# A change to a kernel

A Trainium2 kernel in raw Bass. Each change is traced through the code before it is run; then its result is given, and at the end why.

## The inputs

From the reference program:

~~~python
D_MODEL = 1024
BATCH = 1
SEQ = 256
DEPTH = 2
N_MIXERS = 2
HEAD_DIM = 64
FOX_HEADS = D_MODEL // HEAD_DIM
DIL_HEADS = D_MODEL // HEAD_DIM
DIL_CONFIGS = ((128, 1), (512, 4), (2048, 16))
N_DIL_GROUPS = len(DIL_CONFIGS)
ROPE_THETA = 500000.0
ROPE_DIM = HEAD_DIM // 4
D_FF = 2816
Q_BLOCK = 128
EPS = 1e-6
MACARON_WEIGHT = 0.5
N_SUBLAYERS = 3
N_FOX_LAYERS = (DEPTH + 1) // 2
N_DIL_LAYERS = DEPTH // 2
FOX_IN = 3 * FOX_HEADS * HEAD_DIM + FOX_HEADS
DIL_IN = N_DIL_GROUPS * 3 * DIL_HEADS * HEAD_DIM
GRID_W = 64
NA_HEADS = 8
NA_HEAD_DIM = 64
NA_WIN_ROWS = 8
NA_WIN_COLS = 16
NA_W = NA_HEADS * NA_HEAD_DIM
RET_HEADS = 4
RET_QK_DIM = 128
RET_V_DIM = 256
RET_CHUNK = 128
RET_QK_W = RET_HEADS * RET_QK_DIM
RET_V_W = RET_HEADS * RET_V_DIM
ROPE_BASE = 10000.0
IN_SIZES = (NA_W, NA_W, NA_W, RET_QK_W, RET_QK_W, RET_V_W, RET_V_W, D_MODEL, D_MODEL)
IN_SPLITS = tuple(int(s) for s in np.cumsum(IN_SIZES)[:-1])
D_IN = int(sum(IN_SIZES))
CONV_W = 3
def setup_inputs(seed=0):
    out = dict(first_inputs(seed))
    for name, value in second_inputs(seed + 1).items():
        if name != "x":
            out[name + "_2"] = value
    return out
def setup_inputs(seed=0):
    import zlib
    import numpy as np
    out = dict(_drawn_inputs(seed))
    spreads = {}
    factors = {'mod_b': 5.387,
     'norm_g': 8.0,
     'fox_q_g': 8.0,
     'fox_k_g': 8.0,
     'dil_q_g': 8.0,
     'dil_k_g': 8.0,
     'na_rpb_2': 64.0,
     'ret_decay_f_2': 25.376,
     'ret_decay_b_2': 25.632,
     'w_branch_a_2': 3.574,
     'conv_b_2': 8.0}
    for name, (base, spread) in spreads.items():
        noise = np.random.default_rng([zlib.crc32(name.encode()), seed]).standard_normal(out[name].shape)
        drawn = base * np.exp(spread * noise) if base else spread * noise
        out[name] = __import__('jax').numpy.asarray(drawn.astype(out[name].dtype))
    for name, factor in factors.items():
        out[name] = (out[name] * factor).astype(out[name].dtype)
    return out
~~~

## The kernel

This version passes the check below. Parts that the changes do not touch are left out, as marked.

~~~python
import math
from contextlib import ExitStack
import concourse.bass as bass
from concourse import mybir
F32 = mybir.dt.float32
F32R = mybir.dt.float32r
I32 = mybir.dt.int32
ALU = mybir.AluOpType
ACT = mybir.ActivationFunctionType
AX = mybir.AxisListType
P = 128
T = 256
D = 1024
NC = D // P
F = 2816
FB = F // P
RAW = 6
CONV = 3
# ... lines 19 to 21 left out
G0, G1, G2, G3, D0, D1, D2, D3 = range(8)
# ... lines 23 to 36 left out
class Plan:
    def __init__(self, a):
        self.a = a
        self.steps = []
# ... lines 41 to 47 left out
        self.free = [None] * 8
# ... lines 49 to 61 left out
    def ev(self, engine, name, n=1):
        self.count[name] = self.count.get(name, 0) + n
        tok = (name, self.count[name])
        self.recent[engine] = tok
        return tok
    def add(self, kind, **kw):
        kw["kind"] = kind
        self.steps.append(kw)
        return kw
# ... lines 71 to 79 left out
    def piece_unit(self, w, c0, kind="w", nk=NC):
        for k0 in range(0, nk, 4):
            self.piece(kind, [((4, 512), 0, 512, self.view(w, k0, k0 + 4, c0, c0 + 512))])
    def piece_pair(self, w0, a0, w1, a1):
        for k0 in (0, 4):
# ... lines 85 to 87 left out
        use = self.use
# ... lines 89 to 100 left out
        pc = self.pieces[self.next_dma]
        slot = self.next_dma % RAW
# ... lines 103 to 108 left out
        pc = self.pieces[self.next_conv]
# ... lines 110 to 114 left out
        hi, lo = self.ev("act", "w_hi"), self.ev("dve", "w_lo")
# ... lines 116 to 138 left out
    def feature(self, src, need, nk=NC, banks=None, tail=None):
        b0, b1 = banks or self.next_pair()
        bank_free = [self.free[b0], self.free[b1]]
        for k0 in range(0, nk, 4):
            n = min(4, nk - k0)
            end = tail and k0 + 4 >= nk
            pc = self.take(2 if end else CONV)
            kw = dict(src=src, b0=b0, b1=b1, k0=k0, n=n, nk=nk, c=pc["c"], w_lo=pc["w_lo"],
                      need=[need(k0 + kk) for kk in range(n)], bank_free=bank_free if k0 == 0 else [])
# ... lines 148 to 157 left out
            self.add("feature", **kw)
            self.used(pc, tok)
            self.run_beside()
# ... lines 161 to 173 stand in the diff
        self.x_read = tok
        self.run_turns()
        return b0, b1, tok
    def need_x(self, kc):
        return self.x_split[kc]
    def mod_unit(self, i, u, bank, ahead=CONV):
        bank_free = self.free[bank]
        for h in range(2):
            pc = self.take(ahead)
# ... lines 183 to 186 left out
        row = self.ev("act", "mod_row")
        self.add("mod_row", bank=bank, mod_mm=tok, row_free=self.mod_row_free)
        self.free[bank] = row
        self.mod_turns.append(lambda: self.mod_turn(i, u, bank, row))
    def mod_turn(self, i, u, bank, row):
        bank_free = self.free[bank]
        turned = self.ev("pe", "mod_turned")
# ... lines 194 to 197 left out
        self.free[bank] = col
        tok = s["mod_bias"] = self.ev("dve", "mod_col")
# ... lines 200 to 205 left out
        tok = self.ev("act", "square")
# ... lines 207 to 209 left out
        tok = self.ev("pe", "stat")
# ... lines 211 to 218 left out
        rec = self.ev("dve", "recip")
        self.add("rstd", stat=stat, eps=eps, src=src, diag=diag, summed=summed, sqrt=sq)
        self.free[src] = diag
# ... lines 222 to 224 left out
        rows = self.ev("pe", "rows")
# ... lines 226 to 228 left out
        rows = self.rstd(stat, 0, between=between)
# ... lines 230 to 249 left out
        self.free[G1] = t1
# ... lines 251 to 253 left out
        hi = self.ev("act", "split_hi")
        lo = self.ev("dve", "split_lo")
# ... lines 256 to 265 left out
        hi, lo = self.ev("act", "h_hi"), self.ev("dve", "h_lo")
# ... lines 267 to 270 left out
        b0, b1, tok = self.feature("x", self.need_x)
        s = q % 2
        ta = self.ev("act", "gate_act")
        td = self.ev("dve", "hidden")
        self.add("gateup", s=s, b0=b0, b1=b1, piece=tok, e_free=self.e_free[s], gate_act=ta)
        self.free[b0], self.free[b1] = ta, td
        self.hidden_split(q, s, 1, td)
    def down(self, q, tail=None):
        bank_free = []
# ... lines 280 to 283 left out
        pc = self.take(2 if end else CONV)
        kw = dict(q=q, c=pc["c"], w_lo=pc["w_lo"], bank_free=bank_free, need=[self.h_ready[2 * q], self.h_ready[2 * q + 1]])
# ... lines 286 to 307 left out
    def out_unit(self, u, src, need, tail=None):
# ... lines 309 to 313 left out
        first = [True]
# ... lines 315 to 321 left out
        self.feature(src, need, banks=(D2, D3), tail=on_bank)
        tail.flush(0)
# ... lines 324 to 353 stand in the diff
            self.add("exp", name=name, j=j, n=rec[j][1], biased=rec[j][0])
            rec[j][0] = tok
        def weigh(j):
            tr, td = self.ev("dve", "weighed"), self.ev("dve", "weighed")
            self.add("weigh", name=name, j=j, n=rec[j][1], expd=rec[j][0], recip=tr)
# ... lines 359 to 372 stand in the diff
            tok, te = self.ev("pe", "turned"), self.ev("act", "pt")
            self.add("turn_pair", name=name, p=p, n=n, weighed=[rec[2 * p][0], rec[2 * p + 1][0]], bank_free=self.free[D2],
                     turned=tok, pt_free=list(self.pt_free))
            self.free[D2] = te
# ... lines 377 to 379 left out
        def values(p):
            c, qt = p // 2, p % 2
            bank = D3 if compact else G2 + c % 2
            kl = rec[2 * p][2]
# ... lines 384 to 389 left out
        def step_of(p):
# ... lines 391 to 404 left out
            if after:
                after(p)
        if compact:
            return [lambda p=p: step_of(p) for p in range(10)]
# ... lines 409 to 418 stand in the diff
    def emit_keep(self, name, res):
        def emit(c, bank, tok):
            res[c] = self.ev("act", "kept")
            self.add("o_keep", name=name, c=c, bank=bank, value=tok)
            self.free[bank] = res[c]
        return emit
    def mix_attention(self, hh, name, compact, **kw):
        if hh == 0:
            self.o_ready = [None] * 4
            self.beside.extend(self.attention(name, lambda qt: P * (qt + 1), self.at, self.emit_keep(name, self.o_ready),
                                              compact=compact, **kw))
            return
# ... lines 431 to 437 stand in the diff
        t3, t4, t5 = self.ev("dve", "hn_rec"), self.ev("dve", "hn_mul"), self.ev("dve", "hn_out")
        t6 = None
        if turned:
# ... lines 441 to 444 left out
        self.free[b0] = self.free[b1] = t4
        out = t7 if turned else t5
        self.turns.append(lambda: self.head_turn(name, out, dst, 1.0))
    def head_turn(self, name, after, dst, scale):
        tk = self.ev("pe", "head_turn")
        te = self.ev("act", "head_kept")
        self.add("head_turn", name=name, after=after, dst=dst, scale=scale, bank_free=[self.free[D0], self.free[D1]], head_turn=tk)
        self.free[D0] = self.free[D1] = te
        self.tm_free = tk
        self.at.append(te)
    def keep_v(self, b0, b1, tok, name, c0=0):
        t = self.ev("act", "v_kept")
        self.add("keep_v", name=name, b0=b0, b1=b1, piece=tok, c0=c0)
        self.free[b0] = self.free[b1] = t
# ... lines 459 to 463 left out
    def turn_split(self, after, banks):
        bank_free = [self.free[b] for b in banks]
        turns = [self.ev("pe", "y_turn") for _ in range(8)]
        self.add("y_turn", after=after, banks=banks, bank_free=bank_free)
        res = []
        for j in range(4):
            hi, lo = self.ev("act", "split_hi"), self.ev("dve", "split_lo")
# ... lines 471 to 475 left out
    def __init__(self, plan, update, mode, lag=2):
        self.plan, self.update, self.mode, self.lag = plan, update, mode, lag
        self.queue = []
        self.tok = None
# ... lines 480 to 503 left out
class Program(Plan):
    def fox_begin(self):
        self.barrier()
        self.at = []
# ... lines 508 to 513 left out
    def fox_f(self):
        b, _ = self.next_pair()
        pc = self.take()
        tok = self.ev("pe", "piece")
        acts = [self.ev("act", "forget") for _ in range(4)]
# ... lines 519 to 522 left out
        self.free[b] = acts[0]
# ... lines 524 to 527 left out
        b0, b1, tok = self.token(self.need_x)
# ... lines 529 to 540 left out
        self.at = []
# ... lines 542 to 545 left out
        self.gain = self.ev("dve", "gain")
        self.add("dil_gain", late=self.late)
# ... lines 548 to 561 stand in the diff
    def rope_tables(self):
        sin = [self.ev("act", "rope_sin") for _ in range(2)][-1]
        self.rope_set = self.ev("pool", "rope_set")
        self.add("rope_tables", angles=self.rope_pool, rope_sin=sin)
    def layer_norm(self, i, j, nxt, stat):
# ... lines 567 to 575 left out
        self.free[G0] = self.x_ready[-1]
        rows = self.rstd(tk, 1, G1, G0)
        self.pair = 0
        pend = []
        def low(m, hi):
            lo = self.ev("dve", "x_lo")
            self.add("ln_lo", m=m, x_hi=hi, x=self.x_ready[m])
            self.x_split[m] = [hi, lo]
        for m in range(NC):
# ... lines 585 to 587 left out
            hi = self.ev("act", "x_hi") if nxt else None
# ... lines 589 to 597 left out
        self.free[G0] = t1
# ... lines 599 to 602 left out
        self.at = []
        self.nat = []
        self.bias_ready = [None] * 4
# ... lines 606 to 612 left out
        self.add(what, i=i)
# ... lines 614 to 616 left out
        tok = ("late_in", self.count["late_in"])
        self.bias_ready[c] = self.ev("pool", "na_bias")
        self.add("na_bias", i=i, c=c, late=tok, after=after)
    def na_in(self, u):
        b0, b1, tok = self.feature("x", self.need_x) if u < 2 else self.token(self.need_x)
        t = self.ev("act", "na_kept")
        self.add("na_keep", u=u, b0=b0, b1=b1, piece=tok)
        self.free[b0] = self.free[b1] = t
# ... lines 625 to 631 stand in the diff
            if p in (1, 3):
                self.na_bias(i, p // 2 + 2, self.recent["dve"])
        self.beside.extend(lambda p=p: with_bias(p) for p in range(len(steps)))
# ... lines 635 to 652 left out
    def ret_in(self, u):
        b0, b1, tok = self.token(self.need_x)
        if u < 2:
            r = [(self.ev("dve", "rot_a"), self.ev("dve", "rot_b")) for _ in range(2)]
            self.add("rotate", u=u, b0=b0, b1=b1, piece=tok, late=self.late, tm_free=self.tm_free, decay=self.decay_ready,
                     turned=[x[0] for x in r])
# ... lines 659 to 667 left out
    def ret(self, h):
        b = D0 + h % 2
        tok, tp = self.ev("pe", "ret_s"), self.ev("dve", "ret_p")
        self.add("ret", h=h, b=b, ready=list(self.at), bank_free=self.free[b], ret_s=tok, decay=self.decay_ready,
                 pt_free=self.pt_free[h % 2])
        self.free[b] = tp
# ... lines 674 to 676 left out
        tok = self.ev("pe", "ret_o")
# ... lines 678 to 683 left out
        self.free[bo] = nrm
# ... lines 685 to 690 left out
        b0, b1, tok = self.feature("x", self.need_x)
        t = self.ev("act", "gate_sig")
        self.add("gate", u=u, b=b, b0=b0, piece=tok)
        self.free[b0] = self.free[b1] = self.sig[b][u] = t
# ... lines 695 to 701 left out
        self.free[b0] = self.free[b1] = self.sig[b][u] = t
# ... lines 703 to 710 left out
        hi, lo = self.ev("act", "p_hi"), self.ev("dve", "p_lo")
# ... lines 712 to 715 left out
        b0, b1, tok = self.feature("x", self.need_x)
        self.ple = self.ev("act", "ple_sig")
        self.add("plegate", b0=b0, piece=tok, ple_free=self.ple_free)
        self.free[b0] = self.free[b1] = self.ple
    def pleproj(self, u):
        b0, b1, tok = self.feature("p", lambda kc: self.p_split, nk=2)
# ... lines 722 to 725 left out
        self.free[b0] = self.free[b1] = t
# ... lines 727 to 730 left out
        b0, b1, tok = self.feature("x", self.need_x)
        s = q % 2
        res = []
# ... lines 734 to 740 left out
        ta, td = self.ev("act", "conv_gelu"), self.ev("dve", "gated")
# ... lines 742 to 744 left out
        steps = []
# ... lines 746 to 961 left out
        self.eng, self.sem, self.seen = eng, sem, {}
    def wait_ge(self, tok):
        if tok is not None:
            name, value = tok
            if self.seen.get(name, 0) < value:
                self.eng.wait_ge(self.sem[name], value)
                self.seen[name] = value
def build(nc, a, out):
    root = ExitStack()
    with root:
        plan = Program(a)
        plan.lay_out()
        sem = {n: root.enter_context(nc.semaphore(n)) for n in SEMAPHORES}
# ... lines 975 to 979 left out
        def named(name, shape, dt=F32, ctx=root):
            name_of[0] = name
            return sb(shape, dt, ctx)
# ... lines 983 to 986 left out
        xhi = named("xhi", [P, NC, T], F32R)
        xlo = named("xlo", [P, NC, T], F32R)
# ... lines 989 to 1000 left out
        ng = named("ng", [P, 6, NC])
# ... lines 1002 to 1008 left out
        ps = root.enter_context(nc.psum_tensor("ps", [P, 8, 512], F32))
        def scratch(c, n):
            return dict(S=named("S", [P, 4, n], F32, c), PT=named("PT", [P, 2, n], F32, c), nm=named("nm", [P, 16], F32, c), rs=named("rs", [P, 16], F32, c), ri=named("ri", [P, 16], F32, c))
# ... lines 1012 to 1021 left out
        qkv = {}
        attn = {}
# ... lines 1024 to 1037 left out
        with ExitStack() as c:
            for g in range(3):
                qkv["dil", "q", g] = named("dqT", [P, 4, T], F32, c)
                qkv["dil", "k", g] = named("dkT", [P, 4, T], F32, c)
                qkv["dil", "v", g] = named("dv", [P, 2, 512], F32, c)
            dil_tm = named("dtm", [P, 2, 512], F32, c)
# ... lines 1044 to 1052 stand in the diff
            sg = named("sg", [P, 2, 2, 1024], F32, c)
            with ExitStack() as r:
                ret_v = named("rv", [P, 2, 1024], F32, r)
# ... lines 1056 to 1075 left out
        acts = {"x": (xhi, xlo), "m": (mhi, mlo), "ya": (yahi, yalo), "p": (phi, plo)}
        outs = {("fox", 0): fox_o, ("fox", 1): fox_o, ("dil", 0): dil_o, ("dil", 1): dil_o}
# ... lines 1078 to 1081 left out
        def groups(name):
            kind, hh = name
            every = range(3) if kind == "dil" else (hh,)
            return [tuple(qkv[kind, n, g] for n in "qkv") for g in every]
        def two(b0):
            return ps[:, b0:b0 + 2, :].rearrange("p b n -> p (b n)")
        def dblk(m):
# ... lines 1089 to 1094 stand in the diff
            q = Queue(nc.sync, sem)
            nc.sync.dma_start(ccol[:, :], a["c"]).then_inc(sem["c_in"], 16)
            nc.sync.dma_start(modb[:, :, :], a["mod_b"]).then_inc(sem["mod_in"], 16)
            nc.sync.dma_start(ng[:, :, :], a["norm_g"]).then_inc(sem["mod_in"], 16)
            for pc in plan.pieces:
                q.wait_ge(pc["slot_free"])
                for shape, c0, c1, src in pc["srcs"]:
                    v = raw[:, pc["slot"], 0:pc["n"]].rearrange("p (k n) -> p k n", k=shape[0])[:, :, c0:c1]
                    nc.sync.dma_start(v, src).then_inc(sem[pc["landed"][0]], 16)
# ... lines 1104 to 1108 left out
        def pe_program():
            q = Queue(nc.tensor, sem)
            def mm(o, lhs, rhs, start, stop):
                return nc.tensor.matmul(o, lhs, rhs, start=start, stop=stop, skip_group_check=True)
            def triple(o, w, v, h, l, first, final):
                mm(o, w, h, first, False)
                mm(o, v, h, False, False)
                return mm(o, w, l, False, final)
# ... lines 1117 to 1122 stand in the diff
                    ah, al = acts[s["src"]]
                    for t in s["bank_free"]:
                        q.wait_ge(t)
                    q.wait_ge(s["w_lo"])
                    vh, vl = weights(s["c"], s["n"], 512)
                    def place(m):
                        return ps[:, s["b0"] if m < 2 else s["b1"], (m % 2) * T:(m % 2 + 1) * T]
                    if k == "feature":
                        for kk in range(s["n"]):
                            kc = s["k0"] + kk
                            q.wait_ge(s["need"][kk][0])
# ... lines 1134 to 1137 left out
                            q.wait_ge(s["need"][kk][1])
                            for m in range(4):
                                ins = mm(place(m), vh[:, kk, m * P:(m + 1) * P], al[:, kc, :], False, kc == s["nk"] - 1)
                    else:
                        for kk in range(s["n"]):
                            q.wait_ge(s["need"][kk][0])
                            q.wait_ge(s["need"][kk][1])
                        for kk in range(s["n"]):
                            kc = s["k0"] + kk
# ... lines 1147 to 1150 left out
                elif k == "token":
                    for t in s["bank_free"]:
                        q.wait_ge(t)
                    q.wait_ge(s["w_lo"])
                    vh, vl = weights(s["c"], 4, 512)
                    for kk in range(4):
# ... lines 1157 to 1168 stand in the diff
                    for t in s["bank_free"]:
                        q.wait_ge(t)
                    q.wait_ge(s["w_lo"])
                    vh, vl = weights(s["c"], 2, 1024)
                    def block(kk, m):
                        kc = 2 * s["q"] + kk
                        return triple(dblk(m), vh[:, kk, m * P:(m + 1) * P], vl[:, kk, m * P:(m + 1) * P], hhi[:, kc, :],
                                      hlo[:, kc, :], kc == 0 and m % 2 == 0, kc == FB - 1)
                    if k == "down":
                        for kk in range(2):
                            q.wait_ge(s["need"][kk][0])
                            q.wait_ge(s["need"][kk][1])
                            for m in range(NC):
                                ins = block(kk, m)
                    else:
                        for kk in range(2):
                            q.wait_ge(s["need"][kk][0])
                            q.wait_ge(s["need"][kk][1])
# ... lines 1187 to 1204 left out
                        ins = nc.tensor.transpose(ps[:, s["bank"], m * P:(m + 1) * P], mrow[:, m * P:(m + 1) * P], ident[:, :])
# ... lines 1206 to 1213 left out
                elif k == "rows":
# ... lines 1215 to 1220 left out
                    ins.then_inc(sem["rows"])
                elif k == "fox_f":
                    q.wait_ge(s["bank_free"])
                    q.wait_ge(s["w_lo"])
                    vh, vl = weights(s["c"], NC, 16)
                    for kc in range(NC):
                        q.wait_ge(s["need"][kc][0])
                        q.wait_ge(s["need"][kc][1])
# ... lines 1229 to 1233 left out
                elif k == "scores":
                    q.wait_ge(("ident_in", 16))
                    for t in s["ready"]:
                        q.wait_ge(t)
                    for t in s["bank_free"]:
# ... lines 1239 to 1248 stand in the diff
                            ins = mm(ps[:, s["banks"][w], 0:kl], ident[:, h:h + 1].to_broadcast([P, P]), cumT[:, 0:kl], False, True)
# ... lines 1250 to 1260 stand in the diff
                    for t in s["weighed"]:
                        q.wait_ge(t)
                    q.wait_ge(s["bank_free"])
                    w = attn[s["name"][0]]
# ... lines 1265 to 1269 left out
                    ins.then_inc(sem["turned"])
                elif k == "values":
# ... lines 1272 to 1274 left out
                    q.wait_ge(s["ready"])
# ... lines 1276 to 1288 stand in the diff
                    for t in s["bank_free"]:
                        q.wait_ge(t)
                    for c in range(4):
                        for t in range(2):
                            ins = nc.tensor.transpose(ps[:, D0 + c // 2, (c % 2) * T + t * P:(c % 2) * T + (t + 1) * P],
# ... lines 1294 to 1300 left out
                            ins = nc.tensor.transpose(ps[:, s["banks"][c // 2], (c % 2) * T + t * P:(c % 2) * T + (t + 1) * P],
                                                      ret_g[:, t, c * P:(c + 1) * P], ident[:, :])
                        ins.then_inc(sem["y_turn"])
                elif k == "ret":
# ... lines 1305 to 1308 left out
                    qT, kT = qkv["ret", "q", 0], qkv["ret", "k", 0]
# ... lines 1310 to 1321 left out
        def act_program():
            q = Queue(nc.scalar, sem)
            def act(o, i, func, **kw):
                return nc.scalar.activation(o, i, func, **kw)
# ... lines 1326 to 1330 left out
            for s in plan.steps:
# ... lines 1332 to 1345 left out
                    act(mrow[:, :], ps[:, s["bank"], :], ACT.Copy).then_inc(sem["mod_row"])
# ... lines 1347 to 1353 left out
                elif k == "norm":
# ... lines 1355 to 1359 left out
                    c0 = 3 * s["s"] * NC
# ... lines 1361 to 1363 left out
                elif k == "ln":
# ... lines 1365 to 1368 left out
                    if s["nxt"]:
                        q.wait_ge(s["x_read"])
                        act(xhi[:, m, :], x[:, m, :], ACT.Identity, scale=g, bias=b).then_inc(sem["x_hi"])
                    act(x[:, m, :], x[:, m, :], ACT.Identity, scale=g, bias=b).then_inc(sem["x_hi"])
                elif k == "split":
                    q.wait_ge(s["after"])
                    q.wait_ge(s["x_read"])
                    src = x if s["src"] == "x" else outs[s["src"]]
                    act(xhi[:, s["m"], :], src[:, s["m"], :], ACT.Copy).then_inc(sem["split_hi"])
# ... lines 1378 to 1381 left out
                elif k == "hidden":
                    q.wait_ge(s["after"])
                    act(flat(hhi, 2 * s["q"], 2 * s["q"] + 2), e2[:, s["s"], :], ACT.Copy).then_inc(sem["h_hi"])
                elif k == "exp":
                    w, j = attn[s["name"][0]], s["j"]
                    q.wait_ge(s["biased"])
                    sv = w["S"][:, j % 4, 0:s["n"]]
                    act(sv, sv, ACT.Exp, bias=w["nm"][:, j:j + 1], scale=-1.0, accum_out=w["rs"][:, j:j + 1]).then_inc(sem["expd"])
# ... lines 1390 to 1396 stand in the diff
                    for t in s["pt_free"]:
                        q.wait_ge(t)
                    act(attn[s["name"][0]]["PT"][:, :, 0:s["n"]],
# ... lines 1400 to 1409 stand in the diff
                        q.wait_ge(t)
                    q.wait_ge(s["piece"])
                    q.wait_ge(s["tm_free"])
                    act(tm[:, :, :], ps[:, s["b0"]:s["b0"] + 2, :], ACT.Square).then_inc(sem["hn_sq"])
                    q.wait_ge(s["hn_sum"])
# ... lines 1415 to 1426 stand in the diff
                    q.wait_ge(s["late"])
                    act(z, ps[0:16, s["b"], 0:T], ACT.Identity, bias=bf[:, 0:1]).then_inc(sem["forget"])
                    q.wait_ge(s["acts"][0])
                    act(t_, z, ACT.Abs).then_inc(sem["forget"])
                    q.wait_ge(s["acts"][1])
                    act(t_, t_, ACT.Exp, scale=-1.0).then_inc(sem["forget"])
                    q.wait_ge(s["acts"][2])
                    act(l_, t_, ACT.Ln, bias=1.0).then_inc(sem["forget"])
# ... lines 1435 to 1438 left out
                elif k == "na_keep":
                    q.wait_ge(s["piece"])
                    if s["u"] < 2:
                        act(qkv["na", "qk"[s["u"]], 0][:, :, :], ps[:, s["b0"]:s["b0"] + 2, :].rearrange(
                            "p b (c n) -> p (b c) n", c=2), ACT.Copy, scale=-0.125 if s["u"] == 0 else 1.0).then_inc(sem["na_kept"])
                    else:
                        act(qkv["na", "v", 0][:, :, :], ps[:, s["b0"]:s["b0"] + 2, :], ACT.Copy).then_inc(sem["na_kept"])
                elif k == "decay_rate":
# ... lines 1447 to 1449 left out
                    act(dk[:, 2, :], dk[:, 1, :], ACT.Exp, scale=-1.0).then_inc(sem["dk_act"])
                    q.wait_ge(s["a2"])
                    act(dk[:, 3, :], dk[:, 2, :], ACT.Ln, bias=1.0).then_inc(sem["dk_act"])
                elif k == "decay":
# ... lines 1454 to 1456 left out
                    act(flat(dt4[:, h, :, :], 0, 2), flat(rel[:, 0, :, :], 0, 2), ACT.Exp,
                        scale=dk[:, 4, h:h + 1]).then_inc(sem["decay"])
# ... lines 1459 to 1461 left out
                    act(ret_g[:, :, s["c0"]:s["c0"] + 512], ps[:, s["b0"]:s["b0"] + 2, :], ACT.Silu).then_inc(sem["gate_sig"])
# ... lines 1463 to 1484 left out
                    act(ple, two(s["b0"]), ACT.Sigmoid).then_inc(sem["ple_sig"])
# ... lines 1486 to 1497 left out
        def dve_program():
# ... lines 1499 to 1504 left out
            for s in plan.steps:
# ... lines 1506 to 1509 left out
                                    ALU.subtract).then_inc(sem["w_lo"])
# ... lines 1511 to 1521 left out
                    V.tensor_reduce(c0, ps[:, s["bank"], :].rearrange("p (m g n) -> p m g n", m=4, g=4)[:, :, :, 0], AX.X,
                                    ALU.add).then_inc(sem["mod_col"])
# ... lines 1524 to 1568 left out
                elif k == "mean_sub":
# ... lines 1570 to 1572 left out
                    V.tensor_tensor(x[:, m, :], x[:, m, :], ps[:, G0, 0:T], ALU.subtract).then_inc(sem["mean_sub"])
                elif k == "ln":
                    m = s["m"]
                    q.wait_ge(s["rows"])
                    q.wait_ge(s["x"])
                    V.tensor_tensor(x[:, m, :], x[:, m, :], ps[:, G0, 0:T], ALU.mult).then_inc(sem["scaled"])
                elif k == "ln_lo":
# ... lines 1580 to 1582 left out
                    V.tensor_tensor(xlo[:, m, :], x[:, m, :], xhi[:, m, :].bitcast(F32), ALU.subtract).then_inc(sem["x_lo"])
                elif k == "split":
                    q.wait_ge(s["split_hi"])
                    src = x if s["src"] == "x" else outs[s["src"]]
                    V.tensor_tensor(xlo[:, s["m"], :], src[:, s["m"], :], xhi[:, s["m"], :].bitcast(F32),
                                    ALU.subtract).then_inc(sem["split_lo"])
# ... lines 1589 to 1591 left out
                elif k == "hidden":
                    q.wait_ge(s["h_hi"])
                    V.tensor_tensor(flat(hlo, 2 * s["q"], 2 * s["q"] + 2), e2[:, s["s"], :],
                                    flat(hhi, 2 * s["q"], 2 * s["q"] + 2).bitcast(F32), ALU.subtract).then_inc(sem["h_lo"])
                elif k == "bias":
                    kind, w, j = s["name"][0], attn[s["name"][0]], s["j"]
                    p, h = j // 2, j % 2
# ... lines 1599 to 1611 stand in the diff
                    w, j = attn[s["name"][0]], s["j"]
                    q.wait_ge(s["expd"])
                    V.reciprocal(w["ri"][:, j:j + 1], w["rs"][:, j:j + 1]).then_inc(sem["weighed"])
                    q.wait_ge(s["recip"])
                    sv = w["S"][:, j % 4, 0:s["n"]]
                    V.tensor_scalar(sv, sv, w["ri"][:, j:j + 1], None, ALU.mult).then_inc(sem["weighed"])
# ... lines 1618 to 1625 stand in the diff
                        q.wait_ge(t)
                    tv = tm[:, :, :].rearrange("p t (h d) -> p (t h) d", d=64)
# ... lines 1628 to 1726 left out
                    V.tensor_tensor(flat(xlo, 2 * j, 2 * j + 2), ps[:, s["bank"], :], flat(xhi, 2 * j, 2 * j + 2).bitcast(F32),
                                    ALU.subtract).then_inc(sem["split_lo"])
# ... lines 1729 to 1732 left out
                    V.tensor_tensor(t, t, two(s["b0"]), ALU.mult).then_inc(sem["branch_mul"])
# ... lines 1734 to 1749 left out
                    V.tensor_tensor(ple, ple, two(s["b0"]), ALU.mult).then_inc(sem["ple_mul"])
# ... lines 1751 to 1771 left out
        def pool_program():
# ... lines 1773 to 1786 left out
            for s in plan.steps:
# ... lines 1788 to 1829 left out
                elif k == "na_bias":
                    b = nbias[:, s["c"] % 2, :, :, :]
                    q.wait_ge(s["after"])
# ... lines 1833 to 1845 left out
def constants():
# ... lines 1847 to 1849 left out
    s = np.arange(T)
# ... lines 1851 to 1859 stand in the diff
    sign = np.concatenate([-np.ones(8), np.ones(8)]).astype(np.float32)
    k["k_inv"] = np.ascontiguousarray(np.broadcast_to(np.stack([np.concatenate([inv, inv]), sign]), (P, 2, 16)))
    inv = (np.float32(10000.0) ** (-np.arange(64, dtype=np.float32) / 64)).astype(np.float32)
# ... lines 1863 to 1920 left out
~~~

## The check

Each version is built for the chip and then run in the instruction-level simulator with its race detector on. The run must end, and the outputs must be finite and agree with the reference within bounds. A version can fail by a data race, a semaphore race, a deadlock, NaN or inf, wrong values, a read of memory that it has not written, or a refusal by the build. The simulator fills memory that was never written with NaN and refuses most reads of bytes that still belong to an earlier tile.

## Change 1, to the kernel above

~~~diff
--- before.py
+++ after.py
@@ -161,13 +161,13 @@
         self.x_read = tok
         self.run_turns()
         return b0, b1, tok
-    def token(self, need):
+    def token(self, need, by_parity=False):
         b0, b1 = self.next_pair()
         bank_free = [self.free[b0], self.free[b1]]
         for k0 in (0, 4):
             pc = self.take()
             tok = self.ev("pe", "piece")
-            self.add("token", b0=b0, b1=b1, k0=k0, c=pc["c"], w_lo=pc["w_lo"], need=[need(k0 + kk) for kk in range(4)],
+            self.add("token", by_parity=by_parity, b0=b0, b1=b1, k0=k0, c=pc["c"], w_lo=pc["w_lo"], need=[need(k0 + kk) for kk in range(4)],
                      bank_free=bank_free if k0 == 0 else [])
             self.used(pc, tok)
             self.run_beside()
@@ -324,30 +324,28 @@
     def attn_begin(self):
         self.s_free = [None] * 4
         self.pt_free = [None] * 2
-    def attention(self, name, klen, ready, emit, bias_ready=None, row=False, ng=1, compact=False, after=None):
+    def attention(self, name, klen, ready, emit, bias_ready=None, row=False, dilated=False, compact=False, after=None):
         rec = []
         first = [True]
         def score_bank(p, w):
             if compact:
                 return D0 + w
-            return D0 + 2 * w if ng > 1 else D0 + 2 * (p % 2) + w
+            return D0 + 2 * (p % 2) + w
         def scores(p):
             kl = klen(p % 2)
-            n = kl * ng
-            nb = -(-n // 512)
+            n = 2 * kl if dilated else kl
             banks = [score_bank(p, w) for w in range(2)]
-            bank_free = [self.free[banks[w] + b] for w in range(2) for b in range(nb)]
+            bank_free = [self.free[b] for b in banks]
             tok = self.ev("pe", "score")
-            self.add("scores", name=name, p=p, kl=kl, n=n, nb=nb, banks=banks, bank_free=bank_free, row=row,
+            self.add("scores", name=name, p=p, kl=kl, banks=banks, bank_free=bank_free, row=row,
                      ready=ready[:-1] if first[0] else [])
             first[0] = False
             for w in range(2):
                 j = 2 * p + w
                 td = self.ev("dve", "biased")
-                self.add("bias", name=name, j=j, n=n, nb=nb, bank=banks[w], score=tok, s_free=self.s_free[j % 4],
+                self.add("bias", name=name, j=j, n=n, bank=banks[w], score=tok, s_free=self.s_free[j % 4],
                          ready=bias_ready(2 * (p // 2) + w) if bias_ready else None)
-                for k in range(nb):
-                    self.free[banks[w] + k] = td
+                self.free[banks[w]] = td
                 rec.append([td, n, kl])
         def exps(j):
             tok = self.ev("act", "expd")
@@ -359,14 +357,12 @@
             rec[j][0] = td
         def turn(j):
             n = rec[j][1]
-            bt = G0 if n > 512 else G0 + j % 2
-            banks = (G0, G1) if n > 512 else (bt,)
+            bt = G0 + j % 2
             tok, te = self.ev("pe", "turned"), self.ev("act", "pt")
-            self.add("turn", name=name, j=j, n=n, bt=bt, nb=len(banks), weighed=rec[j][0], bank_free=[self.free[b] for b in banks],
+            self.add("turn", name=name, j=j, n=n, bt=bt, weighed=rec[j][0], bank_free=self.free[bt],
                      turned=tok, pt_free=self.pt_free[j % 2])
             self.s_free[j % 4] = tok
-            for b in banks:
-                self.free[b] = te
+            self.free[bt] = te
             rec[j].append(te)
         def turn_pair(p):
             n = rec[2 * p][1]
@@ -409,10 +405,10 @@
         for p in range(10):
             step_of(p)
         return []
-    def emit_split(self, dst, c0, res):
+    def emit_split(self, name, dst, c0, res):
         def emit(c, bank, tok):
             hi, lo = self.ev("act", "o_hi"), self.ev("dve", "o_lo")
-            self.add("o_split", dst=dst, c=c0 + c, bank=bank, value=tok, o_hi=hi)
+            self.add("o_split", name=name, dst=dst, c=c0 + c, bank=bank, value=tok, o_hi=hi)
             self.free[bank] = lo
             res[c] = [hi, lo]
         return emit
@@ -431,7 +427,7 @@
         for c in range(4):
             self.split_chunk(c, name, self.o_ready[c])
         res = [None] * 4
-        self.attention(name, lambda qt: P * (qt + 1), self.at, self.emit_split("x", 4, res), **kw)
+        self.attention(name, lambda qt: P * (qt + 1), self.at, self.emit_split(name[0], "x", 4, res), **kw)
         self.x_split[4:8] = res
     def head_norm(self, b0, b1, tok, name, gain, dst, turned=False, gain_ready=()):
         ta, t1, t2 = self.ev("act", "hn_sq"), self.ev("dve", "hn_sum"), self.ev("act", "hn_sqrt")
@@ -548,14 +544,14 @@
     def dil_in(self, hh, g, r):
         if r == 0 and g == 0:
             self.at = []
-        b0, b1, tok = self.token(self.need_x)
+        b0, b1, tok = self.token(self.need_x, by_parity=r == 2 and g > 0)
         if r < 2:
             self.head_norm(b0, b1, tok, "dil", (r, g), ("dil", "qk"[r], g), turned=True,
                            gain_ready=[self.gain, self.late, self.rope_set])
         else:
             self.keep_v(b0, b1, tok, ("dil", g))
     def dil_attn(self, hh):
-        self.mix_attention(hh, ("dil", hh), compact=False, ng=3)
+        self.mix_attention(hh, ("dil", hh), compact=False, dilated=True)
     def rope_angles(self):
         self.rope_pool = [self.ev("pool", "pool_own") for _ in range(3 + 2 * 11)][-1]
         self.add("rope_angles")
@@ -625,7 +621,7 @@
         self.nat.append(t)
     def na_attn(self, i):
         self.ya_split = [None] * 4
-        steps = self.attention(("na", 0), lambda qt: T, self.nat, self.emit_split("ya", 0, self.ya_split),
+        steps = self.attention(("na", 0), lambda qt: T, self.nat, self.emit_split("na", "ya", 0, self.ya_split),
                                bias_ready=lambda h: self.bias_ready[h // 2], compact=True)
         def with_bias(p):
             steps[p]()
@@ -1044,9 +1040,9 @@
             dil_hs = named("dhs", [P, 3, 16], F32, c)
             dil_ra = named("dra", [P, 2, 8, 32], F32, c)
             dil_o = named("doT", [P, 4, T], F32, c)
-            dil_mask = named("dmask", [P, 1152], F32, c)
+            dil_mask = named("dmask", [P, 768], F32, c)
             dil_gn = named("dgn", [P, 2, 3, 64], F32, c)
-            attn["dil"] = scratch(c, 768)
+            attn["dil"] = scratch(c, 512)
         with ExitStack() as c:
             yahi = named("yahi", [P, 4, T], F32R, c)
             yalo = named("yalo", [P, 4, T], F32R, c)
@@ -1089,6 +1085,10 @@
             return ps[:, D0 + m // 2, (m % 2) * T:(m % 2 + 1) * T]
         def flat(t, k0, k1):
             return t[:, k0:k1, :].rearrange("p k n -> p (k n)")
+        def scattered(o, name):
+            return o.rearrange("p (t i r) -> p t r i", t=2, r=2) if name == "dil" else o
+        def gathered(o, name):
+            return o.rearrange("p (t r i) -> p t r i", t=2, r=2) if name == "dil" else o
         def angle(n):
             return rp[:, n, :, :]
         def sp_program():
@@ -1117,6 +1117,9 @@
             def weights(c, k, n):
                 return (whi[:, c, 0:k * n].rearrange("p (k n) -> p k n", k=k),
                         wlo[:, c, 0:k * n].rearrange("p (k n) -> p k n", k=k))
+            def tokens(t, kc, half, by_parity):
+                return (t[:, kc, :].rearrange("p (i r) -> p r i", r=2)[:, half, :] if by_parity else
+                        t[:, kc, half * P:(half + 1) * P])
             for s in plan.steps:
                 k = s["kind"]
                 if k in ("feature", "feature_half"):
@@ -1157,12 +1160,12 @@
                         kc = s["k0"] + kk
                         q.wait_ge(s["need"][kk][0])
                         for t in range(2):
-                            o, h = ps[:, (s["b0"], s["b1"])[t], :], xhi[:, kc, t * P:(t + 1) * P]
+                            o, h = ps[:, (s["b0"], s["b1"])[t], :], tokens(xhi, kc, t, s["by_parity"])
                             mm(o, h, vh[:, kk, :], kc == 0, False)
                             mm(o, h, vl[:, kk, :], False, False)
                         q.wait_ge(s["need"][kk][1])
                         for t in range(2):
-                            ins = mm(ps[:, (s["b0"], s["b1"])[t], :], xlo[:, kc, t * P:(t + 1) * P], vh[:, kk, :], False,
+                            ins = mm(ps[:, (s["b0"], s["b1"])[t], :], tokens(xlo, kc, t, s["by_parity"]), vh[:, kk, :], False,
                                      kc == NC - 1)
                     ins.then_inc(sem["piece"])
                 elif k in ("down", "down_bank"):
@@ -1239,10 +1242,20 @@
                         q.wait_ge(t)
                     c, qt, kl = s["p"] // 2, s["p"] % 2, s["kl"]
                     for g, (qT, kT, _) in enumerate(groups(s["name"])):
-                        for w in range(2):
-                            bk, off = s["banks"][w] + (g * kl) // 512, (g * kl) % 512
-                            ins = mm(ps[:, bk, off:off + kl], qT[64 * w:64 * w + 64, c, qt * P:(qt + 1) * P],
-                                     kT[64 * w:64 * w + 64, c, 0:kl], True, not s["row"])
+                        if g == 0:
+                            for w in range(2):
+                                h = slice(64 * w, 64 * w + 64)
+                                ins = mm(ps[:, s["banks"][w], 0:kl], qT[h, c, qt * P:(qt + 1) * P], kT[h, c, 0:kl], True,
+                                         not s["row"])
+                            continue
+                        off, n = (g + 1) * kl // 2, kl // 2
+                        first = P - n if g == 2 else 0
+                        for r in range(2):
+                            for w in range(2):
+                                h = slice(64 * w, 64 * w + 64)
+                                ins = mm(ps[64 * r:64 * r + 64, s["banks"][w], off:off + n],
+                                         qT[h, c, qt * P + 64 * r:qt * P + 64 * r + 64],
+                                         kT[h, c, P * r + first:P * r + first + n], True, True)
                     if s["row"]:
                         for w in range(2):
                             h = 8 * s["name"][1] + 2 * c + w
@@ -1250,11 +1263,10 @@
                     ins.then_inc(sem["score"])
                 elif k == "turn":
                     q.wait_ge(s["weighed"])
-                    for t in s["bank_free"]:
-                        q.wait_ge(t)
+                    q.wait_ge(s["bank_free"])
                     w = attn[s["name"][0]]
                     for b in range(s["n"] // P):
-                        o = ps[:, s["bt"] + b // 4, (b % 4) * P:(b % 4 + 1) * P]
+                        o = ps[:, s["bt"], b * P:(b + 1) * P]
                         ins = nc.tensor.transpose(o, w["S"][:, s["j"] % 4, b * P:(b + 1) * P], ident[:, :])
                     ins.then_inc(sem["turned"])
                 elif k == "turn_pair":
@@ -1276,13 +1288,22 @@
                     c, qt, nb = s["p"] // 2, s["p"] % 2, s["kl"] // P
                     every = groups(s["name"])
                     PT = attn[s["name"][0]]["PT"]
-                    tot = nb * len(every)
-                    for b in range(tot):
+                    last = len(every) - 1
+                    for b in range(nb):
                         for w in range(2):
                             hd = 2 * c + w
                             ins = mm(ps[64 * w:64 * w + 64, s["bank"], qt * P:(qt + 1) * P],
-                                     every[b // nb][2][:, b % nb, hd * 64:(hd + 1) * 64], PT[:, w, b * P:(b + 1) * P],
-                                     b == 0, b == tot - 1)
+                                     every[0][2][:, b, hd * 64:(hd + 1) * 64], PT[:, w, b * P:(b + 1) * P],
+                                     b == 0, b == nb - 1 and not last)
+                    for g in range(1, last + 1):
+                        rows = slice(0, P) if qt else slice(64 * g - 64, 64 * g)
+                        b = nb + (g - 1 if qt else 0)
+                        for r in range(2):
+                            for w in range(2):
+                                hd, o = 2 * c + w, 64 * r
+                                ins = mm(ps[64 * w:64 * w + 64, s["bank"], qt * P + o:qt * P + o + 64],
+                                         every[g][2][rows, r, hd * 64:(hd + 1) * 64], PT[rows, w, b * P + o:b * P + o + 64],
+                                         False, g == last)
                     ins.then_inc(sem["value"])
                 elif k == "head_turn":
                     q.wait_ge(s["after"])
@@ -1390,7 +1411,7 @@
                 elif k == "turn":
                     q.wait_ge(s["turned"])
                     q.wait_ge(s["pt_free"])
-                    pv = ps[:, s["bt"]:s["bt"] + s["nb"], :].rearrange("p a n -> p (a n)")[:, 0:s["n"]]
+                    pv = ps[:, s["bt"], 0:s["n"]]
                     act(attn[s["name"][0]]["PT"][:, s["j"] % 2, 0:s["n"]], pv, ACT.Copy).then_inc(sem["pt"])
                 elif k == "turn_pair":
                     q.wait_ge(s["turned"])
@@ -1400,10 +1421,12 @@
                         ps[:, D2, :].rearrange("p (w n) -> p w n", w=2)[:, :, 0:s["n"]], ACT.Copy).then_inc(sem["pt"])
                 elif k == "o_split":
                     q.wait_ge(s["value"])
-                    act(acts[s["dst"]][0][:, s["c"], :], ps[:, s["bank"], 0:T], ACT.Copy).then_inc(sem["o_hi"])
+                    act(scattered(acts[s["dst"]][0][:, s["c"], :], s["name"]), gathered(ps[:, s["bank"], 0:T], s["name"]),
+                        ACT.Copy).then_inc(sem["o_hi"])
                 elif k == "o_keep":
                     q.wait_ge(s["value"])
-                    act(outs[s["name"]][:, s["c"], :], ps[:, s["bank"], 0:T], ACT.Copy).then_inc(sem["kept"])
+                    act(scattered(outs[s["name"]][:, s["c"], :], s["name"][0]), gathered(ps[:, s["bank"], 0:T], s["name"][0]),
+                        ACT.Copy).then_inc(sem["kept"])
                 elif k == "head_norm":
                     tm, hs = tms[s["name"]], hss[s["name"]]
                     for t in s["gain_ready"][:1]:
@@ -1415,12 +1438,30 @@
                     act(hs[:, 1, :], hs[:, 0, :], ACT.Sqrt, scale=1.0 / 64, bias=epst[:, 0:1]).then_inc(sem["hn_sqrt"])
                 elif k == "head_turn":
                     q.wait_ge(s["head_turn"])
-                    act(qkv[s["dst"]][:, :, :], ps[:, D0:D0 + 2, :].rearrange("p b (c n) -> p (b c) n", c=2), ACT.Copy,
-                        scale=s["scale"]).then_inc(sem["head_kept"])
+                    dst, turned = qkv[s["dst"]], ps[:, D0:D0 + 2, :]
+                    if s["dst"][0] == "dil" and s["dst"][1] == "q":
+                        act(dst[:, :, :].rearrange("p c (t r i) -> p (c t) r i", t=2, r=2),
+                            turned.rearrange("p b (c t i r) -> p (b c t) r i", c=2, t=2, r=2), ACT.Copy).then_inc(sem["head_kept"])
+                    elif s["dst"][0] == "dil" and s["dst"][2] == 1:
+                        act(dst[:, :, :].rearrange("p c (r i) -> p c r i", r=2),
+                            turned.rearrange("p b (c i r) -> p (b c) r i", c=2, r=2), ACT.Copy).then_inc(sem["head_kept"])
+                    elif s["dst"][0] == "dil" and s["dst"][2] == 2:
+                        for half in range(2):
+                            ins = act(dst[:, :, :].rearrange("p c (r f i) -> p c r f i", r=2, f=2)[:, :, :, 1 - half, :],
+                                      turned.rearrange("p b (c f i r) -> p (b c) r f i", c=2, f=2, r=2)[:, :, :, half, :], ACT.Copy)
+                        ins.then_inc(sem["head_kept"])
+                    else:
+                        act(dst[:, :, :], turned.rearrange("p b (c n) -> p (b c) n", c=2), ACT.Copy,
+                            scale=s["scale"]).then_inc(sem["head_kept"])
                 elif k == "keep_v":
                     q.wait_ge(s["piece"])
-                    dst = ret_v[:, :, s["c0"]:s["c0"] + 512] if s["name"][0] == "ret" else qkv[s["name"][0], "v", s["name"][1]][:, :, :]
-                    act(dst, ps[:, s["b0"]:s["b0"] + 2, :], ACT.Copy).then_inc(sem["v_kept"])
+                    dst = ret_v[:, :, s["c0"]:s["c0"] + 512] if s["name"][0] == "ret" else qkv[s["name"][0], "v", s["name"][1]]
+                    if s["name"] == ("dil", 2):
+                        act(dst[64:P, :, :], ps[0:64, s["b0"]:s["b0"] + 2, :], ACT.Copy)
+                        act(dst[0:64, :, :], ps[64:P, s["b0"]:s["b0"] + 2, :], ACT.Copy).then_inc(sem["v_kept"])
+                    else:
+                        act(dst[:, :, :] if s["name"][0] != "ret" else dst, ps[:, s["b0"]:s["b0"] + 2, :],
+                            ACT.Copy).then_inc(sem["v_kept"])
                 elif k == "fox_f":
                     z, t_, l_ = fl[:, 0, :], fl[:, 1, :], fl[:, 2, :]
                     q.wait_ge(s["piece"])
@@ -1599,13 +1640,13 @@
                     if kind == "fox":
                         b = causal[:, P:T] if p % 2 == 0 else causal[:, :]
                     elif kind == "dil":
-                        b = dil_mask[:, 0:384] if p % 2 == 0 else dil_mask[:, 384:1152]
+                        b = dil_mask[:, 0:T] if p % 2 == 0 else dil_mask[:, T:3 * T]
                     else:
                         b = nbias[:, (p // 2) % 2, h, p % 2, :]
                     q.wait_ge(s["ready"])
                     q.wait_ge(s["score"])
                     q.wait_ge(s["s_free"])
-                    pv = ps[:, s["bank"]:s["bank"] + s["nb"], :].rearrange("p a n -> p (a n)")[:, 0:s["n"]]
+                    pv = ps[:, s["bank"], 0:s["n"]]
                     V.tensor_tensor_reduce(w["S"][:, j % 4, 0:s["n"]], pv, b, 1.0, 3e38, ALU.add, ALU.min,
                                            w["nm"][:, j:j + 1]).then_inc(sem["biased"])
                 elif k == "weigh":
@@ -1618,8 +1659,8 @@
                 elif k == "o_split":
                     hi, lo = acts[s["dst"]]
                     q.wait_ge(s["o_hi"])
-                    V.tensor_tensor(lo[:, s["c"], :], ps[:, s["bank"], 0:T], hi[:, s["c"], :].bitcast(F32),
-                                    ALU.subtract).then_inc(sem["o_lo"])
+                    V.tensor_tensor(scattered(lo[:, s["c"], :], s["name"]), gathered(ps[:, s["bank"], 0:T], s["name"]),
+                                    scattered(hi[:, s["c"], :].bitcast(F32), s["name"]), ALU.subtract).then_inc(sem["o_lo"])
                 elif k == "head_norm":
                     tm, hs = tms[s["name"]], hss[s["name"]]
                     for t in s["gain_ready"]:
@@ -1851,9 +1892,17 @@
     q = np.arange(P)
     k["k_causal"] = np.where(s[None, :] <= q[:, None] + P, 0.0, BIG).astype(np.float32)
     parts = []
+    parity, nth = q // 64, q % 64
     for qt in range(2):
+        kl = P * (qt + 1)
+        slot = np.arange(kl // 2)
         for window, dil in ((128, 1), (512, 4), (2048, 16)):
-            d = (q[:, None] + P * qt) - np.arange(P * (qt + 1))[None, :]
+            if dil == 1:
+                key = np.broadcast_to(np.arange(kl), (P, kl))
+            else:
+                at = (slot + 64) % P if (dil, qt) == (16, 1) else slot
+                key = 2 * at[None, :] + parity[:, None]
+            d = (P * qt + 2 * nth + parity)[:, None] - key
             parts.append(np.where((d >= 0) & (d <= window) & (d % dil == 0), 0.0, BIG).astype(np.float32))
     k["k_mask"] = np.ascontiguousarray(np.concatenate(parts, axis=1))
     inv = (np.float32(500000.0) ** (-(np.arange(8, dtype=np.float32) * 2.0 / 16))).astype(np.float32)
~~~

### Trace

1. Hunks in order.
- `token` gains `by_parity`, carried in its step.
- `attention`: `ng` becomes `dilated`. The score banks are always `D0 + 2 * (p % 2) + w`, `n = 2 * kl`, and the `nb` loops go.
- `turn`: one bank, `G0 + j % 2`, and a scalar `bank_free`.
- `emit_split` gains `name`, with callers in `mix_attention` and `na_attn`.
- `dil_in` and `dil_attn` pass `by_parity` and `dilated`.
- SBUF: `dmask` goes from 1152 to 768 columns, scratch from 768 to 512.
- New helpers are `scattered`, `gathered` and `tokens`; the `token` matmuls use `tokens`.
- PE `scores` and `values` are rewritten for parity halves, and `turn` for one bank.
- ACT `turn`, `o_split`, `o_keep`, `head_turn` and `keep_v` change, the last two with double writes.
- DVE `bias` and `o_split` change.
- `constants` builds a new `k_mask`.

2. Query order. For "q", `head_turn` writes `(t r i)` from `(t i r)`, so column 128t+64r+i holds token 128t+2i+r. Checks: t=0, r=1, i=0 gives column 64, token 1; t=1, r=1, i=63 gives column 255, token 255. All three groups use this order. The mask's `P * qt + 2 * nth + parity`, with `parity = q // 64` and `nth = q % 64`, is the same map.

3. Key order. Group 0 takes the `else` branch and stays in token order. Group 1 has column 128r+i = token 2i+r. Group 2 writes source half f to slot `1 - half`: column 128r+64(1-f)+i = token 128f+2i+r. Its two copies cover f=0 and f=1, so all 256 columns are written.

4. Scores, qt=0, kl=128. Group 0 fills columns 0..127. For g=1, `off` = 128 and n = 64, with keys 128r+0..63, tokens 2i+r below 128. For g=2, `off` = 192 and `first` = 64, with keys 128r+64..127, which by step 3 are half f=0. The total is 256 = `2 * kl`.
For qt=1, kl=256: offsets are 0, 256 and 384, n = 128 and `first` = 0, so the bank fills to exactly 512 fp32, 2 KiB. Both values of r write their own 64 partitions, so no element stays unwritten.

5. Does the mask match? For qt=0 the widths are 128+64+64 = 256 and `at = slot`. For qt=1 they are 256+128+128 = 512, and for dilation 16 `at = (slot + 64) % P`: slot 0 is token 128+r, as step 3 places f=1 first. The sum 768 is the new `dmask`; the slices are `0:T` and `T:3 * T`. Dropped keys have opposite parity, where `d % 4` or `d % 16` is nonzero, so the old mask had barred them anyway. The load of `dmask` is in left-out lines.

6. Do repeated start flags in one score bank lose data? Each g writes its own columns with start and stop both True and nothing is added later; the Trainium skill's PSUM page says a first matmul clears bits, not data. For "fox", groups(name) has one entry, so only the `g == 0` arm runs and the `row` matmul still adds to it. The two w use different row tiles but banks `D0+..` and `D1+..`, so row tiles do not meet in a bank here.

7. Turn. n = 256 gives two blocks, n = 512 gives four, into one bank at `b * P`. Fox has n of 128 or 256. PE waits on the scalar `bank_free`; `wait_ge` accepts None. `self.free[bt] = te` follows ACT's read, so j+2 waits for it. PT is `[P, 2, 512]` and S `[P, 4, 512]`, enough.

8. Value rows. With `by_parity`, `tokens` takes columns `2i + half`, so V of group 1 has token 2i+r at partition i, index r. `keep_v` for `("dil", 2)` swaps the 64-partition halves: partition 64+i holds token 2i+r, and partition i holds token 128+2i+r.
qt=0: g=1 reads rows 0..63 and g=2 rows 64..127 of block b=1. Transposed score columns 128..191 land on PT rows 0..63, and 192..255 on 64..127. They match.
qt=1: b=2 and b=3 with all rows; group 2's slot order matches the swapped V. PT columns `b*P+o` for r are that parity's queries, and V's index is r. They match.

9. Accumulation. For b=0 both w start on their own quadrants, and every later matmul has start False on columns whose bits group 0 set. The stop falls on `g == last`, or on `nb - 1` when `last` is 0. The qt=1 start clears bits over the finished qt=0 columns, but not data.

10. Row tiles in `values`, qt=0. g=1 uses K rows 0..63 and g=2 rows 64..127, into the same bank, quadrants and columns. The Trainium skill's PSUM page says different row tiles may not access one bank at the same time, and that software must order them. Nothing is issued between the last g=1 matmul and the first g=2 matmul, so on silicon this is a real concern. Whether the check's simulator, which executes instructions and tracks races, orders two matmuls of the one TensorE queue by program order is not settled by the lines. The tensor engine page does say matmuls start and complete in program order. The suspicion stays as a possible B.

11. Output order. `gathered` reads 128t+64r+i and `scattered` writes 128t+2i+r, the inverse of step 2. It is applied to hi, lo, the hi read back, and `o_keep`. Names: `o_split` carries a string, "dil", "fox" or "na"; `o_keep` carries a tuple and passes `[0]`. Both printed `emit_split` callers are updated.

12. Operand shapes. Each ACT pattern has at most three free dims: `(c t) r i` is 8,2,64; group 1 is 4,2,128; group 2 after indexing is 4,2,64. The merges are legal because strides nest: b 512, c 256, t 128. DVE's subtract uses 2,2,64; the skill's scalar-operand page gives that layout three 3-D patterns. The stationary `tokens` operand steps 2 elements along the partition, partitions staying in dim 0. Starts at partition 64 sit on quadrant bounds.

13. Two ACT copies with one increment, in `head_turn` (k, group 2) and `keep_v` (group 2). `head_kept` and `v_kept` each rise once per step, matching one `ev`. Does the increment of the second cover the first? The two write disjoint bytes and neither reads the other's output. The Trainium skill's PSUM page calls ScalarE's queue strict FIFO and says an engine-attached update fires on completion. In-order service supports this, though the pages give no explicit completion order for ScalarE. It leaves a smaller risk of B.

14. Bank hand-over. Dilated scores now use the pairs fox uses, D0/D1 then D2/D3, each freed by its `biased` token. `turn` stays in G0/G1, and values use `G2 + c % 2`. These sets are disjoint. Beyond the bank that is kept, each removed `nb` loop only covered the same operand's second bank, and the score and `turn` operands now lie in one bank.

15. Forecast. The index maps of queries, keys, values, mask and output agree, and no size is exceeded. The riskiest new access is the pair of row-tile matmuls in step 10, ahead of the single increment in step 13. Both run on one in-order queue, and the value sum closes on `ins.then_inc(sem["value"])` of the last matmul. A pass is expected; a PSUM conflict is the next likeliest outcome.

Verdict before the run: it passes the check (chance of passing: 72 in 100).

### Result

The version failed with a data race.

~~~text
PsumBankConflict: PSUM bank conflict (core 0): PE WRITE(ps) and the earlier PE WRITE(ps) both use PSUM bank 2, partitions 0-31, and nothing orders them: the earlier instruction is PE instruction #6397 and engine PE is only synchronized with PE instructions through #6382. PSUM collision: two Tensor Engine matmuls from different row tiles (stationary operands at SBUF partitions 0 and 64, tiling mode 64x64) write the same PSUM bank quadrant (partitions 0-63 and 0-63) without ordering. The PE array runs different row tiles of one tiling mode concurrently; on trn2 this is NRT error 1004 (PSUM_COLLISION) at 4 or more fp32 columns per matmul and silently wrong sums at 1-2 columns.
Prior Instruction I-8096 :  PE Matmult out=[dt.float32@ps_set+1088:[[4096, 64], [1, 64]]] in=[dt.float32@PT_72_set+192:[[1024, 64], [1, 64]], dt.float32@dv_61_set+512:[[1024, 64], [1, 64]]] start_tensor_calc=False stop_tensor_calc=False tile_size=(64, 64) tile_position=(0, 0) 
Current Instruction I-8098 :  PE Matmult out=[dt.float32@ps_set+1024:[[4096, 64], [1, 64]]] in=[dt.float32@PT_72_set+65664:[[1024, 64], [1, 64]], dt.float32@dv_64_set+65536:[[1024, 64], [1, 64]]] start_tensor_calc=False stop_tensor_calc=True tile_size=(64, 64) tile_position=(64, 0) 
  F
~~~

## Trying a fix

Step 10 found it. I-8096 is group 1, r = 1, w = 0 (rows 0..63, bank 2, `ps_set+1088`); I-8098 is group 2, r = 0, w = 0 (rows 64..127, `ps_set+1024`). The two row tiles need a completion wait; program order does not supply it.

~~~diff
--- before.py
+++ after.py
@@ -969,4 +969,5 @@
         plan.lay_out()
         sem = {n: root.enter_context(nc.semaphore(n)) for n in SEMAPHORES}
+        sem["row_tile"] = root.enter_context(nc.semaphore("row_tile"))
         tag = [0]
         def sb(shape, dt, ctx=root):
@@ -1109,4 +1110,5 @@
         def pe_program():
             q = Queue(nc.tensor, sem)
+            row_tiles = 0
             def mm(o, lhs, rhs, start, stop):
                 return nc.tensor.matmul(o, lhs, rhs, start=start, stop=stop, skip_group_check=True)
@@ -1305,4 +1307,8 @@
                                          every[g][2][rows, r, hd * 64:(hd + 1) * 64], PT[rows, w, b * P + o:b * P + o + 64],
                                          False, g == last)
+                        if not qt and g < last:
+                            ins.then_inc(sem["row_tile"])
+                            row_tiles += 1
+                            q.wait_ge(("row_tile", row_tiles))
                     ins.then_inc(sem["value"])
                 elif k == "head_turn":
~~~

The last group 1 matmul raises `row_tile`, and PE waits for it before any group 2 matmul, so the row tiles are ordered. The count rises by one per wait, and PE alone uses it, so no other token shifts. At `qt` = 1 both groups use all rows. One semaphore is added. The remaining risks are the later full-row matmuls into the same bank, and faults in the output copies that the stop hid. Chance of passing: 80 in 100.

The patched version passed the check.

The run confirms that waiting on `row_tile` between the qt=0 trips of g=1 and g=2 clears the conflict and that the check reports no second fault behind it; the patched version was not run on a chip. The patch cures the fault and keeps the whole change. It gives up the overlap of the two row tiles, also between trips of different `w`, which share no quadrant. No other printed place needs the wait: the two `w` of `scores` use different banks.

## Why change 1 failed

The rule is in the message and on the Trainium skill's PSUM page: different row tiles of one tiling mode may not write one bank and quadrant together, and software must keep them apart. Disjoint columns do not help. Before the change, every matmul in `values` contracted all 128 rows of `PT[:, w, ...]`, so there was one row tile and queue order was enough. A chip would be harmed: the page measured error 1004 at four or more fp32 columns, and these matmuls have 64.

The trace in hindsight. Step 10 found the lines and the rule, then left the order within the TensorE queue as "not settled by the lines" and set against the suspicion that matmuls "start and complete in program order". That order does not prevent overlap: the Trainium skill's tensor engine page runs matmuls in different row groups concurrently, starting about 4 ns apart. Step 15 then closed it with "Both run on one in-order queue". The printed `rows` slices, the shared `s["bank"]` and the absence of a wait in the g loop decided it.

Step 10's pair was the last g=1 and first g=2 matmul; those are on different quadrants (w=1, then w=0). The named pair has one matmul between its two.

Step 1's "always" is also inexact: the `compact` arm of `score_bank` still returns `D0 + w`. That did not bear on the failure.

Step 13's suspicion, two ACT copies under one increment, was not reported, and the patched version passes with both pairs in place. No chip run shows their effect.

To carry over. When a change splits a contraction into partition slices that start at different row-tile positions, check whether unsynchronised matmuls of one tiling mode write the same PSUM bank and quadrant, even at different columns. TensorE program order does not separate them.
